# A change to a kernel

A Trainium2 kernel in raw Bass. Each change is traced through the code before it is run; then its result is given, and at the end why.

## The inputs

From the reference program:

~~~python
D_MODEL = 1024
BATCH = 1
SEQ = 512
DEPTH = 2
DEC_BATCH = 1
DEC_SEQ = 64
PAST_LEN = 128
CHUNK = 64
N_A = DEPTH // 2
N_B = DEPTH - N_A
RET_HEADS = 4
RET_DK = D_MODEL // RET_HEADS
RET_DV = 2 * RET_DK
RET_V = RET_HEADS * RET_DV
FOX_HEADS = 16
FOX_DH = D_MODEL // FOX_HEADS
FOX_W = FOX_HEADS * FOX_DH
D_FF = 2816
Q_BLOCK = 128
ROPE_BASE = 10000.0
EPS = 1e-6
kernel_name = "yoco_retention_fox_macaron_stream"
_drawn_inputs = setup_inputs
def setup_inputs(seed: int = 0) -> dict:
    key = jax.random.key(seed)
    ks = jax.random.split(key, 24)
    nrm = lambda k, shape, scale: jax.random.normal(k, shape, jnp.float32) * scale
    gain = lambda k, shape: 1.0 + 0.05 * jax.random.normal(k, shape, jnp.float32)
    return {
        'x_prompt': nrm(ks[0], (BATCH, SEQ, D_MODEL), 1.0),
        'x_sample': nrm(ks[1], (DEC_BATCH, DEC_SEQ, D_MODEL), 1.0),
        'state_ret': nrm(ks[2], (N_A, DEC_BATCH, RET_HEADS, RET_DK, RET_DV), 0.1),
        'cache_k': nrm(ks[3], (DEC_BATCH, PAST_LEN, FOX_HEADS, FOX_DH), 1.0),
        'cache_v': nrm(ks[4], (DEC_BATCH, PAST_LEN, FOX_HEADS, FOX_DH), 1.0),
        'cache_logf': jax.nn.log_sigmoid(3.0 + nrm(ks[5], (DEC_BATCH, PAST_LEN, FOX_HEADS), 1.0)),
        'ffn1_g': gain(ks[6], (DEPTH, D_MODEL)),
        'ffn1_w_in': nrm(ks[7], (DEPTH, D_MODEL, 2 * D_FF), D_MODEL ** -0.5),
        'ffn1_w_out': nrm(ks[8], (DEPTH, D_FF, D_MODEL), D_FF ** -0.5),
        'mix_g': gain(ks[9], (DEPTH, D_MODEL)),
        'ffn2_g': gain(ks[10], (DEPTH, D_MODEL)),
        'ffn2_w_in': nrm(ks[11], (DEPTH, D_MODEL, 2 * D_FF), D_MODEL ** -0.5),
        'ffn2_w_out': nrm(ks[12], (DEPTH, D_FF, D_MODEL), D_FF ** -0.5),
        'ret_w_in': nrm(ks[13], (N_A, D_MODEL, 2 * D_MODEL + 2 * RET_V), D_MODEL ** -0.5),
        'ret_gn_g': gain(ks[14], (N_A, RET_V)),
        'ret_w_out': nrm(ks[15], (N_A, RET_V, D_MODEL), RET_V ** -0.5),
        'kv_g': gain(ks[16], (D_MODEL,)),
        'fox_w_kvf': nrm(ks[17], (D_MODEL, 2 * FOX_W + FOX_HEADS), D_MODEL ** -0.5),
        'fox_b_f': jnp.linspace(1.0, 5.0, FOX_HEADS, dtype=jnp.float32) + nrm(ks[18], (FOX_HEADS,), 0.1),
        'fox_w_q': nrm(ks[19], (N_B, D_MODEL, FOX_W), D_MODEL ** -0.5),
        'fox_w_out': nrm(ks[20], (N_B, FOX_W, D_MODEL), FOX_W ** -0.5),
        'final_g': gain(ks[21], (D_MODEL,)),
    }
def setup_inputs(seed=0):
    import zlib
    import numpy as np
    out = dict(_drawn_inputs(seed))
    spreads = {}
    factors = {'state_ret': 6.378, 'cache_logf': 4.347}
    for name, (base, spread) in spreads.items():
        noise = np.random.default_rng([zlib.crc32(name.encode()), seed]).standard_normal(out[name].shape)
        drawn = base * np.exp(spread * noise) if base else spread * noise
        out[name] = __import__('jax').numpy.asarray(drawn.astype(out[name].dtype))
    for name, factor in factors.items():
        out[name] = (out[name] * factor).astype(out[name].dtype)
    return out
~~~

## The kernel

This version passes the check below. Parts that the changes do not touch are left out, as marked.

~~~python
from contextlib import ExitStack
import numpy as np
import concourse.bass as bass
from concourse import mybir
F32 = mybir.dt.float32
F32R = mybir.dt.float32r
BF16 = mybir.dt.bfloat16
I32 = mybir.dt.int32
ALU = mybir.AluOpType
ACT = mybir.ActivationFunctionType
AX_X = mybir.AxisListType.X
P = 128
D = 1024
KD = D // P
TP, TS = 512, 64
T = TP + TS
TA = 288
CUTS = ((0, TA), (TA, T))
PAST = 128
# ... lines 20 to 25 left out
FOX_HEADS = 16
PAIRS = FOX_HEADS // 2
EPS = 1e-6
RAW, SPLIT = 4, 2
DEEP = 4
SPREAD_AT = 5
TAIL_STEPS = 13
KMAX = 12
TT = 5
# ... lines 35 to 45 stand in the diff
O_BANK = [7, 4, 6, 5, 7]
SP_BANK, SN_BANK = (4, 6), (5, 7)
OWN_FILL = {3: 0, 4: 1, 5: 2, 7: 3}
TAIL_DVE, TAIL_ACT, TAIL_ORDER = (0, 1, 4), (2, 3), (0, 2, 1, 3, 4)
GN_STEPS = 2 * TT + 3 + 3 * 3
PAIR_LOADS = 8
# ... lines 52 to 55 left out
C_COS, C_SIN, C_ID, C_TRI, C_TRIS = 0, T, 2 * T, 2 * T + P, 2 * T + 2 * P
C_QDEC = C_TRIS + TS
C_KDEC = C_QDEC + HEADS * TS
# ... lines 59 to 62 left out
def constant_tables():
    pos = np.concatenate([np.arange(TP), PAST + np.arange(TS)]).astype(np.float32)
# ... lines 65 to 85 left out
def encoder(nc, A, O):
    sections = []
    def ffn_sections(name):
        for part, (_, n) in enumerate(FF_PARTS):
# ... lines 90 to 98 left out
    first, units_of, blocks, following, at = {}, {}, {}, {}, 0
    for n, (name, units, kt) in enumerate(sections):
        assert units % 4 == 0
        first[name], units_of[name], blocks[name] = at, units, kt
# ... lines 103 to 119 left out
    with ExitStack() as ctx:
        def sem(name):
            return ctx.enter_context(nc.semaphore(name))
        base = nc.sbuf_base + (-nc.sbuf_base) % 64
        place = {"fixed": base}
        def sb(region, name, shape, dt=F32):
            size = int(np.prod(shape[1:])) * mybir.dt.size(dt)
            off = place[region]
            place[region] = off + size + (-size) % 32
            assert place[region] <= nc.sbuf_usable_end, (name, place[region])
            return nc.alloc_sbuf_tensor_at(name, list(shape), dt, offset=off)
        h = sb("fixed", "h", [P, KD, T])
        xh = sb("fixed", "xh", [P, KD, T], F32R)
        xl = sb("fixed", "xl", [P, KD, T], F32R)
        raw = sb("fixed", "raw", [P, RAW, KMAX, P])
        wh = sb("fixed", "wh", [P, SPLIT, KMAX, P], F32R)
        wl = sb("fixed", "wl", [P, SPLIT, KMAX, P], F32R)
# ... lines 137 to 145 left out
        idb = sb("fixed", "idb", [P, P], BF16)
        trib = sb("fixed", "trib", [P, P], BF16)
        trisb = sb("fixed", "trisb", [P, TS], BF16)
        scrap = sb("fixed", "scrap", [P, 1])
        ident = const[:, C_ID:C_ID + P]
# ... lines 151 to 191 left out
        cumf = sb("kv", "cumf", [FOX_HEADS, T + PAST])
        ones_row = sb("kv", "ones_row", [FOX_HEADS, TP])
        clf = sb("kv", "clf", [P, FOX_HEADS])
        ftok = sb("kv", "ftok", [P, TT, FOX_HEADS])
        qT = sb("fox", "qT", [P, 4, T])
        kTp = sb("fox", "kTp", [P, 2, T])
        kTc = sb("fox", "kTc", [P, PAIRS, P])
        vp = sb("fox", "vp", [P, 2, 6, P])
        bias = sb("fox", "bias", [P, 2, 2, TP])
# ... lines 201 to 229 stand in the diff
        ytok = sb("tail", "ytok", [P, TT, D])
        yT = sb("tail", "yT", [P, 2, T])
        sq7 = sb("tail", "sq7", [P, T])
        tv, ty, tn = [sb("tail", n, [P, TT]) for n in ("tv", "ty", "tn")]
        ps = ctx.enter_context(nc.psum_tensor("ps", [P, 8, 512], F32))
        def unit_psum(s, ring=2):
            return pair_psum(2 * (s % ring))
        def pair_psum(bank):
            end = 512 * (bank + 1)
            return ps[:, :, :].rearrange("p b c -> p (b c)")[:, end - TA:end - TA + T]
        kT_dram = nc.dram_tensor("kT_scratch", (D, T), F32, kind="Internal").ap()
        cum_dram = nc.dram_tensor("cum_scratch", (FOX_HEADS, T + PAST), F32, kind="Internal").ap()
        raw_ready = [sem(f"raw_ready{i}") for i in range(RAW)]
        hi_ready = sem("hi_ready")
        lo_ready = sem("lo_ready")
        unit_done = sem("unit_done")
        taken = sem("taken")
# ... lines 247 to 315 left out
        pair_in = [sem(f"pair_in{i}") for i in range(2)]
# ... lines 317 to 319 left out
        qk_done = sem("qk_done")
        max_ready = sem("max_ready")
        exp_done = sem("exp_done")
        rinv_ready = sem("rinv_ready")
        p_ready = sem("p_ready")
        pt_done = sem("pt_done")
        first_copied = sem("first_copied")
        second_copied = sem("second_copied")
# ... lines 328 to 334 stand in the diff
        yt_done = sem("yt_done")
        ytok_ready = sem("ytok_ready")
        sq7_ready = sem("sq7_ready")
# ... lines 338 to 352 left out
        def _(sp):
            def load(u, s, src, kt):
                if not (isinstance(u, int) and u < RAW):
                    sp.wait_ge(lo_ready, u - RAW + 1)
                sp.dma_start(raw[:, s % RAW, 0:kt, :], src).then_inc(raw_ready[s % RAW], 16)
# ... lines 358 to 375 left out
            def x_half(n):
                c = slice(512 * n, 512 * n + 512)
                sp.dma_start(xtok[:, 0:4, c], A["x_prompt"][0].rearrange("(i p) d -> p i d", p=P)[:, :, c]).then_inc(x_in[n], 16)
                sp.dma_start(xtok[0:TS, 4, c], A["x_sample"][0][:, c]).then_inc(x_in[n], 16)
            first_w = tiles_of(A["ffn1_w_in"][0])
            sp.dma_start(const[:, C_ID:C_ID + P], A["tables"][:, C_ID:C_ID + P]).then_inc(ident_in, 16)
# ... lines 382 to 387 left out
            sp.dma_start(const[:, 0:C_ID], A["tables"][:, 0:C_ID]).then_inc(const_in, 16)
            sp.dma_start(const[:, C_TRI:C_ALL], A["tables"][:, C_TRI:C_ALL]).then_inc(const_in, 16)
# ... lines 390 to 392 left out
            def ret_in_loads(u0, hd):
                tiles = [c0 + w * hd + c for c0, w in ((0, 2), (KD, 2), (2 * KD, 4), (4 * KD, 4)) for c in range(w)]
# ... lines 395 to 411 left out
            for n in range(2):
                sp.wait_ge(kT_stored[n], 16 * KD // 2)
                sp.wait_ge(kv_stored[n], 32 * KD)
            sp.wait_ge(cum_stored, 16)
            sp.wait_ge(unit_done, first["q"])
# ... lines 417 to 421 left out
            def pair(t, b):
                got = pair_in[b]
                sp.dma_start(kTp[:, b, :], new_keys[t]).then_inc(got, 16)
                for e in range(2):
                    sp.dma_start(bias[:, b, e, :], sums[t][e:e + 1, 0:TP].to_broadcast((P, TP))).then_inc(got, 16)
                    sp.dma_start(bias_s[TS * e:TS * e + TS, b, :],
                                 sums[t][e:e + 1, TP:].to_broadcast((TS, PAST + TS))).then_inc(got, 16)
                sp.dma_start(vp[:, b, 0:4, :], prompt_values[t]).then_inc(got, 16)
                sp.dma_start(vp[0:TS, b, 4, :], sample_values[t]).then_inc(got, 16)
                sp.dma_start(vp[:, b, 5, :], old_values[t]).then_inc(got, 16)
            sp.dma_start(ckp[:, :, :], A["cache_k"][0].rearrange("n (t e) d -> n t (e d)", e=2)).then_inc(ck_in, 16)
# ... lines 433 to 435 left out
            for t in range(PAIRS):
                if t < 4:
                    load(first["q"] + 4 + t, t, q_w[4 + t], KD)
# ... lines 439 to 445 stand in the diff
            ffn(A["ffn2_w_in"][1], A["ffn2_w_out"][1], "ffn2_1")
            for n, t in enumerate(TAIL_ORDER):
                sp.wait_ge(*((y_dve, TAIL_DVE.index(t) + 1) if t in TAIL_DVE else (y_act, TAIL_ACT.index(t) + 1)))
                out = O["y_prompt"][0, P * t:P * t + P, :] if t < 4 else O["y_sample"][0]
                sp.dma_start(out, ytok[0:ROWS[t], t, :]).then_inc(y_stored, 16)
            sp.wait_ge(y_stored, 16 * TT)
        def split_hi(act, u, q, s, kt):
            act.wait_ge(raw_ready[s], 16 * q + 16)
            if not (isinstance(u, int) and u < SPLIT):
                act.wait_ge(unit_done, u - SPLIT + 1)
            nc.scalar.copy(wh[:, s % SPLIT, 0:kt, :], raw[:, s, 0:kt, :]).then_inc(hi_ready, 1)
        def split_lo(dve, u, q, s, kt):
            dve.wait_ge(hi_ready, u + 1)
            nc.vector.tensor_tensor(wl[:, s % SPLIT, 0:kt, :], raw[:, s, 0:kt, :],
                                    wh[:, s % SPLIT, 0:kt, :].bitcast(F32), ALU.subtract).then_inc(lo_ready, 1)
# ... lines 461 to 482 left out
        def _(act):
# ... lines 484 to 488 left out
            def ffn(name, gain):
                for part, (j0, n) in enumerate(FF_PARTS):
                    u0, u1 = first[f"{name}_in{part}"], first[f"{name}_out{part}"]
                    def take_in(i, s):
                        act.wait_ge(taken, u0 + 4 * i + s + 1)
                        if s % 2 == 0:
                            nc.scalar.activation(silu[:, s // 2, :], gate[:, s // 2, :], ACT.Silu).then_inc(silu_ready, 1)
                        else:
                            nc.scalar.copy(acth[:, 2 * i + s // 2, :], prod[:, s // 2, :]).then_inc(act_hi, 1)
# ... lines 498 to 535 left out
            def head(hd):
# ... lines 537 to 539 left out
                def values(t):
                    act.wait_ge(vt_done, TT * hd + t + 1)
                    nc.scalar.copy(vtok[0:ROWS[t], t, :], ps[0:ROWS[t], 4 + t % 2, :]).then_inc(vtok_ready, 1)
# ... lines 543 to 545 left out
                def rows(t):
# ... lines 547 to 571 left out
                for c in range(2):
                    act.wait_ge(sp_done, 2 * hd + c + 1)
                    nc.scalar.copy(sp_out[:, c, :], ps[:, SP_BANK[c], :]).then_inc(sp_copied, 1)
                ahead(beside(hd, 6))
                ahead(beside(hd, 7))
                for f in range(4):
                    act.wait_ge(ogt_ready, 8 * hd + 2 * f + 2)
                    act.wait_ge(unit_done, beside(hd, 7) + 1)
                    nc.scalar.copy(ogh[:, f, :], ogt[:, f, :]).then_inc(ogh_ready, 1)
            for hd in range(HEADS):
                head(hd)
            for n in range(KD):
                u = RET_O[HEADS - 1] + n
                split_hi(act, u + 2, (u + 2) // 4, (u + 2) % 4, ret_blocks(u + 2))
                act.wait_ge(taken, u + 1)
# ... lines 587 to 589 left out
            def take_kv(n0):
                def take(i, s):
                    n = n0 + 4 * i + s
                    if n == 3:
                        act.wait_ge(fwp_ready, 2)
                        nc.scalar.copy(fwh[:, :, :], fwp[:, :, :]).then_inc(fwh_ready, 1)
# ... lines 596 to 601 left out
                    nc.scalar.copy(kvtok[:, s % 2, 0:4, :], ps[:, 4 + 2 * (s % 2), :]
                                   .rearrange("p (i d) -> p i d", i=4)).then_inc(kvtok_ready, 1)
                    nc.scalar.copy(kvtok[0:TS, s % 2, 4, :], ps[0:TS, 5 + 2 * (s % 2), 0:P]).then_inc(kvtok_ready, 1)
# ... lines 605 to 616 left out
                split_hi(act, u, u // 4, u % 4, KD)
            def cached_keys(n):
                act.wait_ge(ckt_done, n + 1)
# ... lines 620 to 673 stand in the diff
                if n < APART:
                    x_tile(n, G_FFN2 + KD)
            section(act, "fox_out", split_hi, take_fox)
# ... lines 677 to 688 left out
        def _(dve):
            n_x, n_norm, n_newton = [0], [0], [0]
            def x_tile(j, gain):
                n_x[0] += 1
                dve.wait_ge(xhi_ready, n_x[0])
                nc.vector.scalar_tensor_tensor(xl[:, j, :], h[:, j, :], gains[:, gain + j:gain + j + 1],
                                               xh[:, j, :].bitcast(F32), ALU.mult, ALU.subtract).then_inc(x_ready, 1)
            def make_rstd(bank=4):
# ... lines 697 to 702 left out
                nc.vector.tensor_scalar(nv[0:TS, 4:5], ps[0:TS, bank, 4:5], 1.0 / D, EPS, ALU.mult, ALU.add).then_inc(newton, 1)
# ... lines 704 to 715 left out
                nc.vector.tensor_copy(rstd[:, :], pair_psum(bank)).then_inc(rstd_ready, 1)
                dve.wait_ge(rstd_ready, n_norm[0])
            def take_h(u, s, j, scale, gain, ring=2):
                dve.wait_ge(unit_done, u + 1)
                nc.vector.scalar_tensor_tensor(h[:, j, :], unit_psum(s, ring), scale, h[:, j, :],
                                               ALU.mult, ALU.add).then_inc(taken, 1)
# ... lines 722 to 776 left out
            def head(hd):
                u0 = RET_P[hd]
                def take_own(hd, u, s):
                    def scaled(out, factor):
# ... lines 781 to 815 left out
                def keys(t):
                    dve.wait_ge(kt_done, TT * hd + t + 1)
                    at = C_KDEC + TT * hd + t
# ... lines 819 to 828 left out
                def gated(f):
                    at = G_GN + 4 * hd + f
# ... lines 831 to 951 left out
            def take_kv(u0, n0):
                def take(i, s):
# ... lines 954 to 970 left out
                    nc.vector.tensor_tensor(kvt[:, s % 2, :], unit_psum(s), rstd[:, :], ALU.mult) \
                        .then_inc(taken, 1)
# ... lines 973 to 983 left out
            def take_q(n, place):
                dve.wait_ge(unit_done, first["q"] + n + 1)
                nc.vector.scalar_tensor_tensor(qT[:, n % 4, :], place, (D // FOX_HEADS) ** -0.5,
                                               rstd[:, :], ALU.mult, ALU.mult).then_inc(taken, 1)
            def biased(out, scores, b, top):
                nc.vector.tensor_tensor_reduce(out=out, in0=scores, in1=b, scale=-1.0, scalar=MOST, op0=ALU.add,
# ... lines 990 to 1057 stand in the diff
            section(dve, "fox_out", split_lo, take_fox)
            for n in range(APART, KD):
                x_tile(n, G_FFN2 + KD)
            nc.vector.memset(tv[:, :], 1.0).then_inc(tail_step, 1)
# ... lines 1062 to 1072 left out
            for _ in range(3):
# ... lines 1074 to 1082 left out
        def _(pool):
# ... lines 1084 to 1107 left out
            def h_taken(u0):
                return lambda j: pool.wait_ge(taken, u0 + j + 1)
# ... lines 1110 to 1137 left out
            def decayed_queries(hd):
# ... lines 1139 to 1141 left out
                for c in range(2):
                    at = C_QDEC + TS * hd
# ... lines 1144 to 1200 left out
        def _(pe):
            def product(out, terms, start, stop):
                for n, (w, x) in enumerate(terms):
                    for a, z in CUTS:
                        mm = nc.tensor.matmul(out[:, a:z], w, x[:, a:z],
                                              start=start and n == 0, stop=stop and n == len(terms) - 1)
                return mm
            def tile(m, k):
                return m(k) if callable(m) else m[:, k, :]
            def unit(u, s, kt, mh, ml, before_block=None, ring=2, behind=None):
                pe.wait_ge(lo_ready, u + 1)
                behind = ring if behind is None else behind
                if not (isinstance(u, int) and u < behind):
                    pe.wait_ge(taken, u - behind + 1)
                for k in range(kt):
                    if before_block is not None:
                        before_block(k)
                    b = s % SPLIT
                    mm = product(unit_psum(s, ring), ((wl[:, b, k, :], tile(mh, k)), (wh[:, b, k, :], tile(ml, k)),
                                                (wh[:, b, k, :], tile(mh, k))), k == 0, k == kt - 1)
                mm.then_inc(unit_done, 1)
# ... lines 1222 to 1305 left out
            def head(hd):
# ... lines 1307 to 1309 left out
                def fill(n):
                    u = beside(hd, n)
                    if u is not None and ret_blocks(u) == KD:
                        unit(u, u % 4, KD, xh, xl)
                    elif u is not None:
                        output(u - RET_O[hd - 1], hd - 1)
# ... lines 1316 to 1329 left out
                def scores(t):
                    bank = S_BANK_RET[t]
                    if t == 4:
                        pe.wait_ge(sT_ready, TT * hd + 1)
                    else:
                        pe.wait_ge(vtok_ready if bank < 6 else ktok_ready, TT * hd + (5 if bank % 2 == 0 else 4))
                    out, rows, cols = (ps[:, bank, 0:TP - P * t], slice(P * t, P * t + P), slice(P * t, TP)) if t < 4 else \
                        (ps[0:TS, bank, 0:TS], slice(TP, T), slice(TP, T))
                    for c in range(2):
                        mm = nc.tensor.matmul(out, qk[:, 2 + c, rows], qk[:, c, cols], start=c == 0, stop=c == 1)
                    mm.then_inc(s_done, 1)
                def rows(i):
                    pe.wait_ge(sT_ready, TT * hd + i + 2)
                    for t in range(i + 1):
                        c0 = STOFF[t] + P * (i - t)
# ... lines 1345 to 1419 left out
            def by_token(n, s):
                pe.wait_ge(taken, first["k"] + n + 1)
# ... lines 1422 to 1444 left out
            for s in range(4):
                unit(u0 + KD + s, s, KD, xh, xl)
                if s == 0:
                    pe.wait_ge(gate_step, 3)
                    for t in range(TT):
                        r = ROWS[t]
                        mm = nc.tensor.transpose(ps[0:r, 4, FOX_HEADS * t:FOX_HEADS * (t + 1)], lz[:, P * t:P * t + r],
                                                 ident[0:FOX_HEADS, 0:FOX_HEADS])
                    mm.then_inc(zt_done, 1)
                if s == 1:
# ... lines 1455 to 1457 left out
                    nc.tensor.transpose(ps[0:FOX_HEADS, 7, 0:PAST], clf[:, :], ident)
                    for t in range(TT):
                        r = ROWS[t]
                        out = ps[0:FOX_HEADS, 6, P * t:P * t + P] if t < 4 else ps[0:FOX_HEADS, 7, PAST:PAST + TS]
                        mm = nc.tensor.transpose(out, ftok[0:r, t, :], ident[0:r, 0:r])
# ... lines 1463 to 1466 left out
            for s in range(4):
                unit(u0 + KD + 4 + s, s, KD, xh, xl)
                by_token(KD + 3 + s, (s - 1) % 4)
            by_token(2 * KD - 1, 3)
# ... lines 1471 to 1564 stand in the diff
            unit(QU + 1, 1, KD, xh, xl, spread_rstd)
            pe.wait_ge(ck_in, 16)
            for n in range(2):
                for t in range(4):
# ... lines 1569 to 1612 stand in the diff
        "fox_b_f", "fox_w_q", "fox_w_out", "final_g"]
_OUTS = [("y_prompt", (1, TP, D)), ("y_sample", (1, TS, D)), ("state_ret_prompt", (1, 1, HEADS, DK, DV)),
         ("k_prompt", (1, TP, FOX_HEADS, 64)), ("v_prompt", (1, TP, FOX_HEADS, 64)), ("logf_prompt", (1, TP, FOX_HEADS)),
         ("state_ret_sample", (1, 1, HEADS, DK, DV)), ("k_sample", (1, TS, FOX_HEADS, 64)),
         ("v_sample", (1, TS, FOX_HEADS, 64)), ("logf_sample", (1, TS, FOX_HEADS))]
def kernel(**inputs):
# ... lines 1619 to 1624 left out
    ins = {name: nc.dram_tensor(f"in_{name}", a.shape, mybir.dt.from_np(a.dtype), kind="ExternalInput").ap()
           for name, a in arrays.items()}
    outs = {name: nc.dram_tensor(f"out_{name}", shape, F32, kind="ExternalOutput").ap() for name, shape in _OUTS}
    encoder(nc, ins, outs)
    r = _run(nc, [{f"in_{name}": a for name, a in arrays.items()}], core_ids=[0])
    return tuple(r.results[0][f"out_{name}"] for name, _ in _OUTS)
~~~

## The check

Each version is built for the chip and then run in the instruction-level simulator with its race detector on. The run must end, and the outputs must be finite and agree with the reference within bounds. A version can fail by a data race, a semaphore race, a deadlock, NaN or inf, wrong values, a read of memory that it has not written, or a refusal by the build. The simulator fills memory that was never written with NaN and refuses most reads of bytes that still belong to an earlier tile.

## Change 1, to the kernel above

~~~diff
--- before.py
+++ after.py
@@ -35,11 +35,17 @@
 ROWS = [P, P, P, P, TS]
 KEYS = [128 * (i + 1) for i in range(4)]
 SOFF = [0, 128, 384, 768]
-S_TILES = (3, 2, 0, 1)
-S_GROUP = {3: 0, 2: 1, 0: 1, 1: 2}
-S_PLACE = {3: (2, 0), 2: (3, 0), 0: (3, 384), 1: (4, 0)}
-PT_BLOCKS = (((3, 0), (3, 1), (3, 2), (3, 3)), ((2, 0), (2, 1), (2, 2), (0, 0)), ((1, 0), (1, 1)))
-PT_COLUMN = {ij: 512 * n + P * m for n, blocks in enumerate(PT_BLOCKS) for m, ij in enumerate(blocks)}
+S_TILES = ((3, 2, 0, 1), (1, 3, 2, 0))
+S_SCORED = ({3: 1, 2: 2, 0: 2, 1: 3}, {1: 3, 3: 4, 2: 5, 0: 5})
+S_PLACE = ({3: (2, 0), 2: (3, 0), 0: (3, 384), 1: (6, 0)}, {3: (4, 0), 2: (5, 0), 0: (5, 384), 1: (6, 256)})
+S_ORDER = ((0, 3), (1, 3), (0, 2), (1, 1), (0, 0), (1, 2), (0, 1), (1, 0))
+MASK_ORDER = ((0, 3), (0, 2), (0, 0), (0, 1), (1, 1), (1, 3), (1, 2), (1, 0))
+MASK_SIGNALS = ((0, 3), (0, 0), (1, 1), (1, 3), (1, 0))
+S_BEHIND = ((0, 0), (1, 0), (0, 1))
+PTOFF = [0, 512, 1024, 896]
+PT_BLOCKS = (((0, 0), (1, 0), (2, 0), (3, 0)), ((1, 1), (2, 1), (3, 1), (3, 3)), ((2, 2), (3, 2)))
+PT_PLACE = (((2, 0), (3, 0), (6, 0)), ((4, 0), (5, 0), (6, 256)))
+FILL = ((2, 2, 2, 2),) * 5 + ((2, 1, 1, 1), (1, 1, 1, 0), (2, 2, 2, 1))
 APART = 6
 STOFF = [0, 512, 896, 1152]
 S_BANK_RET = [5, 7, 4, 6, 5]
@@ -201,29 +207,21 @@
         bias_s = sb("fox", "bias_s", [P, 2, PAST + TS])
         sc = sb("fox", "sc", [P, 2, 1280])
         sc_s = sb("fox", "sc_s", [P, PAST + TS])
-        pt = sb("fox", "pt", [P, 1280])
+        pt = sb("fox", "pt", [P, 2, 1280])
         pts = sb("fox", "pts", [P, 2, P])
-        osb = sb("fox", "osb", [P, 4, P])
         foxh = sb("fox", "foxh", [P, APART, T], F32R)
         place["fox_early"] = place["fox"]
         foxl = sb("fox", "foxl", [P, APART, T], F32R)
         ckp = sb("fox_early", "ckp", [P, PAIRS, P])
         nmx = sb("fox", "nmx", [P, 9])
-        rsum = sb("fox", "rsum", [P, 2, 9])
+        rsum = sb("fox", "rsum", [P, 9])
         rinv = sb("fox", "rinv", [P, 9])
-        turns = []
-        for t in range(PAIRS):
-            turns += [("first", t, 0), ("second", t, 0)] + ([("out", t - 1, 0)] if t else []) + [("third", t, 0)]
-            turns += [("first", t, 1), ("second", t, 1), ("third", t, 1), ("sample", t, 0), ("sample_out", t, 0)]
-        turns.append(("out", PAIRS - 1, 0))
-        def turn_bank(kind, t, e=0):
-            return 5 + turns.index((kind, t, e)) % 2
-        def turns_by(kind, t, e=0):
-            return sum(k != "sample_out" for k, _, _ in turns[:turns.index((kind, t, e)) + 1])
         def fox_hi(t):
             return foxh[:, t, :] if t < APART else xh[:, t, :]
         def fox_lo(t):
             return foxl[:, t, :] if t < APART else xl[:, t, :]
+        def sample_out(t):
+            return ps[:, 7, 192:192 + TS] if t < PAIRS - 1 else ps[:, 4, 0:TS]
         xtok = sb("io", "xtok", [P, TT, D])
         grow = sb("io", "grow", [G_ALL, P])
         sqx = sb("io", "sqx", [P, KD // 2, T])
@@ -328,7 +326,6 @@
         third_copied = sem("third_copied")
         pts_copied = sem("pts_copied")
         av_done = sem("av_done")
-        osb_ready = sem("osb_ready")
         foxh_ready = sem("foxh_ready")
         fox_ready = sem("fox_ready")
         y_ready = sem("y_ready")
@@ -439,7 +436,7 @@
                 else:
                     load(first["fox_out"] + t - 4, t - 4, out_w[t - 4], KD)
                 if t + 2 < PAIRS:
-                    sp.wait_ge(av_done, 3 * (t + 1))
+                    sp.wait_ge(av_done, 2 * (t + 1))
                     pair(t + 2, t % 2)
             for s in range(4):
                 load(first["fox_out"] + 4 + s, s, out_w[4 + s], KD)
@@ -620,54 +617,52 @@
                 nc.scalar.copy(kTc[:, 4 * n:4 * n + 4, :], ps[:, 6 + n, :].rearrange("p (t n) -> p t n", t=4)) \
                     .then_inc(kTc_ready, 1)
             def exp_head(t, e):
-                for n, i in enumerate(S_TILES):
+                for n, i in enumerate(S_TILES[e]):
                     act.wait_ge(max_ready, 9 * t + 4 * e + n + 1)
                     p = sc[:, e, SOFF[i]:SOFF[i] + KEYS[i]]
                     nc.scalar.activation(p, p, ACT.Exp, bias=nmx[:, 4 * e + i:4 * e + i + 1], scale=-1.0,
-                                         accum_out=rsum[:, t % 2, 4 * e + i:4 * e + i + 1]).then_inc(exp_done, 1)
+                                         accum_out=rsum[:, 4 * e + i:4 * e + i + 1]).then_inc(exp_done, 1)
             def exp_sample(t):
                 act.wait_ge(max_ready, 9 * t + 9)
                 nc.scalar.activation(sc_s[:, :], sc_s[:, :], ACT.Exp, bias=nmx[:, 8:9], scale=-1.0,
-                                     accum_out=rsum[:, t % 2, 8:9]).then_inc(exp_done, 1)
+                                     accum_out=rsum[:, 8:9]).then_inc(exp_done, 1)
             def copy_first(t, e):
-                act.wait_ge(pt_done, turns_by("first", t, e))
-                nc.scalar.copy(pt[:, 0:512], ps[:, turn_bank("first", t, e), :]).then_inc(first_copied, 1)
+                act.wait_ge(pt_done, 7 * t + 3 * e + 1)
+                nc.scalar.copy(pt[:, e, 0:512], ps[:, PT_PLACE[e][0][0], :]).then_inc(first_copied, 1)
             def copy_third(t, e):
-                act.wait_ge(pt_done, turns_by("third", t, e))
-                nc.scalar.copy(pt[:, 1024:1280], ps[:, turn_bank("third", t, e), 0:256]).then_inc(third_copied, 1)
+                bank, c0 = PT_PLACE[e][2]
+                act.wait_ge(pt_done, 7 * t + 3 * e + 3)
+                nc.scalar.copy(pt[:, e, 1024:1280], ps[:, bank, c0:c0 + 256]).then_inc(third_copied, 1)
             def copy_sample(t):
-                act.wait_ge(pt_done, turns_by("sample", t))
-                bank = turn_bank("sample", t)
-                nc.scalar.copy(pts[:, 0, :], ps[:, bank, 0:P]).then_inc(pts_copied, 1)
-                nc.scalar.copy(pts[0:TS, 1, :], ps[0:TS, bank, P:2 * P]).then_inc(pts_copied, 1)
+                act.wait_ge(pt_done, 7 * t + 7)
+                nc.scalar.copy(pts[:, 0, :], ps[:, 7, 256:256 + P]).then_inc(pts_copied, 1)
+                nc.scalar.copy(pts[0:TS, 1, :], ps[0:TS, 7, 256 + P:512]).then_inc(pts_copied, 1)
+            def prompt_hi(t):
+                act.wait_ge(av_done, 2 * t + 1)
+                nc.scalar.copy(fox_hi(t)[:, 0:TP], ps[:, 7, :]).then_inc(foxh_ready, 1)
             def sample_hi(t):
-                act.wait_ge(av_done, 3 * t + 3)
-                nc.scalar.copy(fox_hi(t)[:, TP:T], ps[:, turn_bank("sample_out", t), 0:TS]).then_inc(foxh_ready, 1)
-            def prompt_hi(t):
-                act.wait_ge(pt_done, turns_by("out", t))
-                nc.scalar.copy(fox_hi(t)[:, 0:TP], ps[:, turn_bank("out", t), :]).then_inc(foxh_ready, 1)
+                act.wait_ge(av_done, 2 * t + 2)
+                nc.scalar.copy(fox_hi(t)[:, TP:T], sample_out(t)).then_inc(foxh_ready, 1)
             ahead(first["q"] + 2)
             cached_keys(0)
             cached_keys(1)
-            exp_head(0, 0)
             for t in range(PAIRS):
+                exp_head(t, 0)
+                if t:
+                    prompt_hi(t - 1)
+                exp_head(t, 1)
                 if t:
                     sample_hi(t - 1)
-                exp_head(t, 1)
                 exp_sample(t)
                 copy_first(t, 0)
+                copy_third(t, 0)
                 if t < PAIRS - 1:
                     ahead(first["q"] + t + 3)
-                if t:
-                    prompt_hi(t - 1)
-                copy_third(t, 0)
-                if t < PAIRS - 1:
-                    exp_head(t + 1, 0)
                 copy_first(t, 1)
                 copy_third(t, 1)
                 copy_sample(t)
+            prompt_hi(PAIRS - 1)
             sample_hi(PAIRS - 1)
-            prompt_hi(PAIRS - 1)
             def take_fox(i, s):
                 n = 4 * i + s
                 act.wait_ge(taken, first["fox_out"] + n + 1)
@@ -990,68 +985,64 @@
                                                op1=ALU.min, accum_out=top).then_inc(max_ready, 1)
             def max_head(t, e):
                 dve.wait_ge(pair_in[t % 2], 16 * PAIR_LOADS * (t // 2 + 1))
-                if t:
-                    dve.wait_ge(pt_done, turns_by("third", t - 1, e))
-                for i in S_TILES:
-                    dve.wait_ge(qk_done, 6 * t + 3 * e + S_GROUP[i] + 1)
-                    bank, c0 = S_PLACE[i]
+                for i in S_TILES[e]:
+                    dve.wait_ge(qk_done, 6 * t + S_SCORED[e][i])
+                    bank, c0 = S_PLACE[e][i]
                     biased(sc[:, e, SOFF[i]:SOFF[i] + KEYS[i]], ps[:, bank, c0:c0 + KEYS[i]],
                            bias[:, t % 2, e, 0:KEYS[i]], nmx[:, 4 * e + i:4 * e + i + 1])
             def max_sample(t):
                 dve.wait_ge(qk_done, 6 * t + 6)
-                if t:
-                    dve.wait_ge(pt_done, turns_by("sample", t - 1))
-                biased(sc_s[:, :], ps[:, 4, 256:256 + PAST + TS], bias_s[:, t % 2, :], nmx[:, 8:9])
+                biased(sc_s[:, :], ps[:, 7, 0:PAST + TS], bias_s[:, t % 2, :], nmx[:, 8:9])
+            def normalise_head(t, e):
+                dve.wait_ge(exp_done, 9 * t + 4 * e + 4)
+                nc.vector.reciprocal(rinv[:, 4 * e:4 * e + 4], rsum[:, 4 * e:4 * e + 4]).then_inc(rinv_ready, 1)
+                dve.wait_ge(rinv_ready, 3 * t + e + 1)
+                for i in range(4):
+                    p = sc[:, e, SOFF[i]:SOFF[i] + KEYS[i]]
+                    scaled = nc.vector.tensor_scalar(p, p, rinv[:, 4 * e + i:4 * e + i + 1], None, ALU.mult)
+                scaled.then_inc(p_ready, 1)
             def normalise_sample(t):
                 dve.wait_ge(exp_done, 9 * t + 9)
-                nc.vector.reciprocal(rinv[:, 8:9], rsum[:, t % 2, 8:9]).then_inc(rinv_ready, 1)
-                dve.wait_ge(rinv_ready, 2 * t + 1)
+                nc.vector.reciprocal(rinv[:, 8:9], rsum[:, 8:9]).then_inc(rinv_ready, 1)
+                dve.wait_ge(rinv_ready, 3 * t + 3)
                 nc.vector.tensor_scalar(sc_s[:, :], sc_s[:, :], rinv[:, 8:9], None, ALU.mult).then_inc(p_ready, 1)
             def copy_second(t, e):
-                dve.wait_ge(pt_done, turns_by("second", t, e))
-                nc.vector.tensor_copy(pt[:, 512:1024], ps[:, turn_bank("second", t, e), :]).then_inc(second_copied, 1)
-            def scale_out(t):
-                dve.wait_ge(exp_done, 9 * t + 8)
-                nc.vector.reciprocal(rinv[:, 0:8], rsum[:, t % 2, 0:8]).then_inc(rinv_ready, 1)
-                dve.wait_ge(rinv_ready, 2 * t + 2)
-                dve.wait_ge(av_done, 3 * t + 2)
-                nc.vector.tensor_tensor(osb[:, :, :].rearrange("p i (e d) -> p i e d", e=2),
-                                        ps[:, 7, :].rearrange("p (i e d) -> p i e d", i=4, e=2),
-                                        rinv[:, 0:8].rearrange("p (e i) -> p i e", e=2).unsqueeze(3).to_broadcast((P, 4, 2, TS)),
-                                        ALU.mult).then_inc(osb_ready, 1)
+                dve.wait_ge(pt_done, 7 * t + 3 * e + 2)
+                nc.vector.tensor_copy(pt[:, e, 512:1024], ps[:, PT_PLACE[e][1][0], :]).then_inc(second_copied, 1)
+            def prompt_lo(t):
+                dve.wait_ge(foxh_ready, 2 * t + 1)
+                nc.vector.tensor_tensor(fox_lo(t)[:, 0:TP], ps[:, 7, :], fox_hi(t)[:, 0:TP].bitcast(F32),
+                                        ALU.subtract).then_inc(fox_ready, 1)
             def sample_lo(t):
-                dve.wait_ge(foxh_ready, 2 * t + 1)
-                nc.vector.tensor_tensor(fox_lo(t)[:, TP:T], ps[:, turn_bank("sample_out", t), 0:TS],
-                                        fox_hi(t)[:, TP:T].bitcast(F32), ALU.subtract).then_inc(fox_ready, 1)
-            def prompt_lo(t):
                 dve.wait_ge(foxh_ready, 2 * t + 2)
-                nc.vector.tensor_tensor(fox_lo(t)[:, 0:TP], ps[:, turn_bank("out", t), :],
-                                        fox_hi(t)[:, 0:TP].bitcast(F32), ALU.subtract).then_inc(fox_ready, 1)
+                nc.vector.tensor_tensor(fox_lo(t)[:, TP:T], sample_out(t), fox_hi(t)[:, TP:T].bitcast(F32),
+                                        ALU.subtract).then_inc(fox_ready, 1)
             u = first["q"]
             split_lo(dve, u + 2, None, 2, KD)
             make_rstd()
             take_q(0, pair_psum(0))
             take_q(1, pair_psum(2))
-            max_head(0, 0)
             for t in range(PAIRS):
+                max_head(t, 0)
+                max_head(t, 1)
+                if t:
+                    prompt_lo(t - 1)
+                normalise_head(t, 0)
+                max_sample(t)
+                normalise_head(t, 1)
                 if t:
                     sample_lo(t - 1)
-                max_head(t, 1)
-                max_sample(t)
                 copy_second(t, 0)
+                normalise_sample(t)
+                if t == 6:
+                    take_q(7, pair_psum(0))
+                copy_second(t, 1)
                 if t < PAIRS - 1:
                     split_lo(dve, u + t + 3, None, (t + 3) % 4, KD)
-                if t:
-                    prompt_lo(t - 1)
-                if t < PAIRS - 1:
-                    max_head(t + 1, 0)
-                normalise_sample(t)
-                copy_second(t, 1)
-                if t + 2 < PAIRS:
+                if t < 5:
                     take_q(t + 2, pair_psum(0))
-                scale_out(t)
+            prompt_lo(PAIRS - 1)
             sample_lo(PAIRS - 1)
-            prompt_lo(PAIRS - 1)
             def take_fox(i, s):
                 n = 4 * i + s
                 take_h(first["fox_out"] + n, s, n, 1.0, G_FFN2 + KD if n < APART else None)
@@ -1471,94 +1462,87 @@
             pe.wait_ge(kvtok_ready, 4 * KD)
             ffn("ffn1_1", norm=False)
             QU = first["q"]
-            def query_blocks(n, k0):
-                u = QU + n
-                if k0 == 0:
-                    pe.wait_ge(lo_ready, u + 1)
-                    pe.wait_ge(taken, u)
-                for k in range(k0, k0 + 2):
-                    b = u % SPLIT
-                    mm = product(pair_psum(0), ((wl[:, b, k, :], xh[:, k, :]), (wh[:, b, k, :], xl[:, k, :]),
-                                                (wh[:, b, k, :], xh[:, k, :])), k == 0, k == KD - 1)
-                if k == KD - 1:
+            def blocks_of(u, bank, mh, ml, k0, k1):
+                b = u % SPLIT
+                for k in range(k0, k1):
+                    mm = product(pair_psum(bank), ((wl[:, b, k, :], tile(mh, k)), (wh[:, b, k, :], tile(ml, k)),
+                                                   (wh[:, b, k, :], tile(mh, k))), k == 0, k == KD - 1)
+                if k1 == KD:
                     mm.then_inc(unit_done, 1)
-            def scores(t, e):
-                b, r = t % 2, slice(TS * e, TS * e + TS)
-                for g, tiles in enumerate(((3,), (2, 0), (1,))):
-                    if e:
-                        pe.wait_ge(max_ready, 9 * t + (1, 3, 4)[g])
-                    elif t:
-                        pe.wait_ge(max_ready, 9 * t - 5 + (1, 3, 5)[g])
-                    for i in tiles:
-                        bank, c0 = S_PLACE[i]
-                        out = ps[:, bank, c0:c0 + KEYS[i]]
-                        nc.tensor.matmul(out, qT[r, t % 4, P * i:P * i + P], kTp[r, b, 0:KEYS[i]], start=True, stop=False)
-                        mm = nc.tensor.matmul(out[:, KEYS[i] - P:], idb[:, :], trib[:, :], start=False, stop=True)
-                    if e and g == 2:
-                        for f in range(2):
-                            r = slice(TS * f, TS * f + TS)
-                            nc.tensor.matmul(ps[r, 4, 256:256 + PAST], qT[r, t % 4, TP:T], kTc[r, t, :], start=True, stop=True)
-                            out = ps[r, 4, 256 + PAST:256 + PAST + TS]
-                            nc.tensor.matmul(out, qT[r, t % 4, TP:T], kTp[r, b, TP:T], start=True, stop=False)
-                            mm = nc.tensor.matmul(out, idb[r, r], trisb[r, :], start=False, stop=True)
-                    mm.then_inc(qk_done, 1)
-            def turn_free(kind, t, e=0):
-                at = turns.index((kind, t, e))
-                if at < 2:
-                    return
-                kind, t, e = turns[at - 2]
-                if kind == "first":
-                    pe.wait_ge(first_copied, 2 * t + e + 1)
-                elif kind == "second":
-                    pe.wait_ge(second_copied, 2 * t + e + 1)
-                elif kind == "third":
-                    pe.wait_ge(third_copied, 2 * t + e + 1)
-                elif kind == "sample":
-                    pe.wait_ge(pts_copied, 2 * t + 2)
-                elif kind == "sample_out":
-                    pe.wait_ge(fox_ready, 2 * t + 1)
-                else:
-                    pe.wait_ge(fox_ready, 2 * t + 2)
-            def turn_weights(n, t, e):
-                kind = ("first", "second", "third")[n]
-                turn_free(kind, t, e)
-                pe.wait_ge(exp_done, 9 * t + 4 * e + (1, 3, 4)[n])
-                for m, (i, j) in enumerate(PT_BLOCKS[n]):
-                    mm = nc.tensor.transpose(ps[:, turn_bank(kind, t, e), P * m:P * m + P],
-                                             sc[:, e, SOFF[i] + P * j:SOFF[i] + P * j + P], ident)
-                mm.then_inc(pt_done, 1)
+            n_fill = [2 * KD]
+            def fill(t, slot):
+                for _ in range(FILL[t][slot]):
+                    n, k = divmod(n_fill[0], KD)
+                    n_fill[0] += 1
+                    if k == 0:
+                        pe.wait_ge(lo_ready, QU + n + 1)
+                        pe.wait_ge(taken, QU + n)
+                    if n < PAIRS:
+                        blocks_of(QU + n, 0, xh, xl, k, k + 1)
+                    else:
+                        pe.wait_ge(fox_ready, 2 * k + 2)
+                        blocks_of(QU + n, 0, fox_hi, fox_lo, k, k + 1)
+            def scores(t):
+                b = t % 2
+                pe.wait_ge(pair_in[b], 16 * PAIR_LOADS * (t // 2 + 1))
+                if t:
+                    pe.wait_ge(first_copied, 2 * t)
+                    pe.wait_ge(second_copied, 2 * t)
+                    pe.wait_ge(third_copied, 2 * t)
+                for e, i in S_ORDER:
+                    r = slice(TS * e, TS * e + TS)
+                    bank, c0 = S_PLACE[e][i]
+                    nc.tensor.matmul(ps[:, bank, c0:c0 + KEYS[i]], qT[r, t % 4, P * i:P * i + P], kTp[r, b, 0:KEYS[i]],
+                                     start=(e, i) not in S_BEHIND, stop=False)
+                for e, i in MASK_ORDER:
+                    bank, c0 = S_PLACE[e][i]
+                    mm = nc.tensor.matmul(ps[:, bank, c0 + KEYS[i] - P:c0 + KEYS[i]], idb[:, :], trib[:, :], start=False, stop=True)
+                    if (e, i) in MASK_SIGNALS:
+                        mm.then_inc(qk_done, 1)
+            def scores_sample(t):
+                b = t % 2
+                rows = [slice(TS * e, TS * e + TS) for e in range(2)]
+                for r in rows:
+                    nc.tensor.matmul(ps[r, 7, 0:PAST], qT[r, t % 4, TP:T], kTc[r, t, :], start=True, stop=True)
+                for r in rows:
+                    nc.tensor.matmul(ps[r, 7, PAST:PAST + TS], qT[r, t % 4, TP:T], kTp[r, b, TP:T], start=True, stop=False)
+                for r in rows:
+                    mm = nc.tensor.matmul(ps[r, 7, PAST:PAST + TS], idb[r, r], trisb[r, :], start=False, stop=True)
+                mm.then_inc(qk_done, 1)
+            def turn_weights(t, e):
+                pe.wait_ge(p_ready, 3 * t + e + 1)
+                for n, blocks_n in enumerate(PT_BLOCKS):
+                    bank, c0 = PT_PLACE[e][n]
+                    if n == 2 and e:
+                        pe.wait_ge(third_copied, 2 * t + 1)
+                    for m, (i, j) in enumerate(blocks_n):
+                        mm = nc.tensor.transpose(ps[:, bank, c0 + P * m:c0 + P * m + P],
+                                                 sc[:, e, SOFF[i] + P * j:SOFF[i] + P * j + P], ident)
+                    mm.then_inc(pt_done, 1)
             def turn_sample(t):
-                turn_free("sample", t)
-                pe.wait_ge(p_ready, t + 1)
-                bank = turn_bank("sample", t)
-                nc.tensor.transpose(ps[:, bank, 0:P], sc_s[:, 0:PAST], ident)
-                nc.tensor.transpose(ps[0:TS, bank, P:2 * P], sc_s[:, PAST:], ident).then_inc(pt_done, 1)
-            def turn_out(t):
-                turn_free("out", t)
-                pe.wait_ge(osb_ready, t + 1)
-                for i in range(4):
-                    mm = nc.tensor.transpose(ps[:, turn_bank("out", t), P * i:P * i + P], osb[:, i, :], ident)
-                mm.then_inc(pt_done, 1)
-            def values(t, e):
-                c = slice(TS * e, TS * e + TS)
-                if t and not e:
-                    pe.wait_ge(osb_ready, t)
-                pe.wait_ge(pair_in[t % 2], 16 * PAIR_LOADS * (t // 2 + 1))
-                for i in S_TILES:
-                    pe.wait_ge((first_copied, second_copied, third_copied)[S_GROUP[i]], 2 * t + e + 1)
-                    for j in range(i + 1):
-                        c0 = PT_COLUMN[i, j]
-                        mm = nc.tensor.matmul(ps[:, 7, P * i + TS * e:P * i + TS * e + TS], pt[:, c0:c0 + P],
-                                              vp[:, t % 2, j, c], start=j == 0, stop=j == i)
+                pe.wait_ge(p_ready, 3 * t + 3)
+                if t:
+                    pe.wait_ge(fox_ready, 2 * t)
+                nc.tensor.transpose(ps[:, 7, 256:256 + P], sc_s[:, 0:PAST], ident)
+                nc.tensor.transpose(ps[0:TS, 7, 256 + P:512], sc_s[:, PAST:], ident).then_inc(pt_done, 1)
+            def values(t):
+                pe.wait_ge(pts_copied, 2 * t + 2)
+                pe.wait_ge(first_copied, 2 * t + 2)
+                pe.wait_ge(second_copied, 2 * t + 2)
+                pe.wait_ge(third_copied, 2 * t + 2)
+                for j in range(4):
+                    for e in range(2):
+                        c = slice(TS * e, TS * e + TS)
+                        mm = nc.tensor.matmul(ps[c, 7, P * j:TP], vp[:, t % 2, j, c],
+                                              pt[:, e, PTOFF[j]:PTOFF[j] + TP - P * j], start=j == 0, stop=j == 3)
                 mm.then_inc(av_done, 1)
             def values_sample(t):
-                turn_free("sample_out", t)
-                pe.wait_ge(pts_copied, 2 * t + 2)
-                bank = turn_bank("sample_out", t)
-                for e in range(2):
-                    c = slice(TS * e, TS * e + TS)
-                    nc.tensor.matmul(ps[c, bank, 0:TS], vp[:, t % 2, 5, c], pts[:, 0, c], start=True, stop=False)
-                    mm = nc.tensor.matmul(ps[c, bank, 0:TS], vp[0:TS, t % 2, 4, c], pts[0:TS, 1, c], start=False, stop=True)
+                out = sample_out(t)
+                heads = [slice(TS * e, TS * e + TS) for e in range(2)]
+                for c in heads:
+                    nc.tensor.matmul(out[c, :], vp[:, t % 2, 5, c], pts[:, 0, c], start=True, stop=False)
+                for c in heads:
+                    mm = nc.tensor.matmul(out[c, :], vp[0:TS, t % 2, 4, c], pts[0:TS, 1, c], start=False, stop=True)
                 mm.then_inc(av_done, 1)
             unit(QU, 0, KD, xh, xl, x_arrives())
             sum_partitions()
@@ -1569,44 +1553,34 @@
                     mm = nc.tensor.transpose(ps[:, 6 + n, P * t:P * t + P], ckp[:, 4 * n + t, :], ident)
                 mm.then_inc(ckt_done, 1)
             pe.wait_ge(masks_ready, 3)
-            pe.wait_ge(taken, QU + 2)
-            pe.wait_ge(pair_in[0], 16 * PAIR_LOADS)
-            scores(0, 0)
+            fill(0, 0)
             pe.wait_ge(kTc_ready, 2)
             for t in range(PAIRS):
-                scores(t, 1)
-                turn_weights(0, t, 0)
-                turn_weights(1, t, 0)
-                if t + 2 < PAIRS:
-                    query_blocks(t + 2, 0)
+                pe.wait_ge(taken, QU + max(t + 1, 2))
+                scores(t)
                 if t:
-                    turn_out(t - 1)
-                turn_weights(2, t, 0)
-                if t + 2 < PAIRS:
-                    query_blocks(t + 2, 2)
-                values(t, 0)
-                if t < PAIRS - 1:
-                    pe.wait_ge(taken, QU + t + 2)
-                    pe.wait_ge(pair_in[(t + 1) % 2], 16 * PAIR_LOADS * ((t + 1) // 2 + 1))
-                    scores(t + 1, 0)
-                turn_weights(0, t, 1)
-                turn_weights(1, t, 1)
-                if t + 2 < PAIRS:
-                    query_blocks(t + 2, 4)
-                turn_weights(2, t, 1)
+                    values(t - 1)
+                    fill(t, 0)
+                    pe.wait_ge(fox_ready, 2 * t - 1)
+                    values_sample(t - 1)
+                scores_sample(t)
+                fill(t, 1)
+                turn_weights(t, 0)
+                fill(t, 2)
+                turn_weights(t, 1)
+                fill(t, 3)
                 turn_sample(t)
-                if t + 2 < PAIRS:
-                    query_blocks(t + 2, 6)
-                values(t, 1)
-                values_sample(t)
-            def out_arrives(k):
-                if k == 2:
-                    turn_out(PAIRS - 1)
-                pe.wait_ge(fox_ready, 2 * k + 2)
             FU = first["fox_out"]
-            pe.wait_ge(taken, FU)
-            for n in range(KD):
-                unit(FU + n, n % 4, KD, fox_hi, fox_lo, out_arrives if n == 0 else None)
+            pe.wait_ge(lo_ready, FU + 2)
+            blocks_of(FU + 1, 2, fox_hi, fox_lo, 0, 3)
+            values(PAIRS - 1)
+            values_sample(PAIRS - 1)
+            blocks_of(FU + 1, 2, fox_hi, fox_lo, 3, 5)
+            pe.wait_ge(fox_ready, 2 * PAIRS)
+            blocks_of(FU, 0, fox_hi, fox_lo, KD - 1, KD)
+            blocks_of(FU + 1, 2, fox_hi, fox_lo, 5, KD)
+            for n in range(2, KD):
+                unit(FU + n, n % 4, KD, fox_hi, fox_lo)
             ffn("ffn2_1")
 _INS = ["x_prompt", "x_sample", "state_ret", "cache_k", "cache_v", "cache_logf", "ffn1_g", "ffn1_w_in", "ffn1_w_out",
         "mix_g", "ffn2_g", "ffn2_w_in", "ffn2_w_out", "ret_w_in", "ret_gn_g", "ret_w_out", "kv_g", "fox_w_kvf",
~~~

### Trace

1. The diff, hunk by hunk.
 - Constants: score tiles move to banks 2 to 6, with `S_ORDER`, `MASK_ORDER`, `S_BEHIND`, `PTOFF` and `FILL`.
 - Buffers: `pt` becomes [P,2,1280], `rsum` becomes [P,9], and `osb` and `turns` go. `sample_out` is bank 7 columns 192:256, or bank 4 for the last pair.
 - SP: `av_done` is now counted two per pair.
 - ACT: new copy order, with `pt_done` at seven per pair.
 - DVE: `normalise_head` replaces `scale_out`, and `rinv_ready` and `p_ready` count three per pair.
 - PE: `blocks_of`, `fill`, split `scores`/`scores_sample`, transposed `values`, and a new end section.

2. Accumulation flags. `S_ORDER` starts (0,3) in bank 2, (1,3) in bank 4, (0,2) in bank 3, (1,1) in bank 6 and (1,2) in bank 5. The three `S_BEHIND` tiles, (0,0) in 3, (0,1) in 6 and (1,0) in 5, come later with start false. By the Trainium skill's PSUM page, a starting matmul clears the whole bank's bits, so these tiles overwrite clear columns and the masks then add. Bank 6 is shared by two row tiles, but (1,2), on the same rows as (1,1), stands between (1,1) and (0,1). The values are sound.

3. `qk_done`. The signals fall after (0,3), (0,0), (1,1), (1,3) and (1,0), and the sample is the sixth. Bank 3 is complete at 2, bank 6 at 3, bank 4 at 4 and bank 5 at 5, which matches `S_SCORED`. DVE therefore reads only finished banks. `exp_head` uses the same tile order as `max_head`, so `max_ready` 9t+4e+n+1 names the right tile.

4. Transposed weights. The `PT_BLOCKS` columns are 0:512 for j=0, 512:896 for j=1, 896:1024 for (3,3), and 1024:1280 for (2,2),(3,2). `PTOFF` = 0, 512, 1024, 896 with widths 512, 384, 256, 128 agrees. The output `ps[c, 7, P*j:TP]` accumulates over j, starting with the full 512. The two heads use different quadrants. Shapes close.

5. Are `sc`, `nmx`, `rsum` and `pt` reused safely after their waits went? `max_head(t+1)` waits on `qk_done` from `scores(t+1)`, which waited for all three copies at 2t+2, so the transposes of pair t are over. ACT rewrites `rsum` only after `max_ready` of t+1, later in DVE order than the reciprocals. `copy_first(t+1)` waits for a transpose issued after `values(t)`. All close.

6. Fill counts. `n_fill` begins at 16. Trips 0 to 4 do units 2 to 6, trip 5 does five blocks of unit 7, and trip 6 does three, ending in slot 2. Trip 7 does seven blocks of `FU`. Unit 3 at t=1 needs `taken` QU+3, given by `take_q(2)` at the end of t=0. At t=6 `take_q(7)` follows `normalise_sample(6)`, and unit 7 ends before `turn_weights(6,1)`, so no cycle forms. `scores(7)` needs QU+8, which arrives. `split_lo` at t=5 and t=6 supplies FU and FU+1.

7. Does `prompt_hi(6)` overwrite `xh[:,6,:]` too early? It waits `av_done` 13, from `values(6)` in trip 7, after unit 7 has finished. For FU, k=6 waits `fox_ready` 14, made by `sample_lo(6)` in DVE trip 7 before `normalise_sample(7)`. This closes.

8. The end. `blocks_of(FU+1, 2, ...)` writes banks 2 and 3 with no copy wait of its own. `turn_weights(7,1)` waited `third_copied` 15, after `copy_first(7,0)` in ACT order. `turn_sample(7)` waited `p_ready` 24, after `copy_second(7,0)` in DVE order. Both banks are free. The last sample output uses bank 4, already copied by `first_copied` 16. FU signals `unit_done` before FU+1.

9. Bank 7 in a middle trip, t=3. `values(2)` writes all of it, and `fox_ready` 5 covers `prompt_hi(2)` and `prompt_lo(2)` before `values_sample(2)` writes 192:256. The next PE call is `scores_sample(3)`, writing 0:192 of the same bank on partitions 0-127. What holds it back from readers of 192:256? It contains no wait. ACT's `sample_hi(2)` waits only `act.wait_ge(av_done, 2 * t + 2)`, that is 6, which `values_sample(2)` itself delivers. ACT's previous work, `exp_head(3,1)`, needs `max_ready` up to 35, all given before `prompt_lo(2)`. So nothing orders ACT's read against PE's six matmuls in bank 7.

10. Could the order come indirectly? `sample_lo(2)` on DVE follows `max_sample(3)`, which waited `qk_done` 24, so DVE is safe against PE. ACT has no wait on `qk_done` or on `max_ready` 36 before `sample_hi(2)`; `exp_sample(3)` comes after it. The bytes are disjoint, but the Trainium skill's PSUM page says a collision goes by bank and quadrant, and disjoint columns do not help. Elsewhere the change does guard this case: `third_copied` 2t+1 protects the other half of bank 6, and `fox_ready` 2t protects bank 7 before `turn_sample`.

11. How near are the two in time? After `prompt_hi`, ACT runs four exponentials while DVE does `prompt_lo` and PE then does four short matmuls and the sample scores. PE may finish first on a typical schedule, so a check of actual overlap could stay silent, while a check by ordering would report it. First possible trip: t=1.

12. Weighing. Counts, values, lifetimes and progress close. The one open place is bank 7, where `sample_hi(t-1)` meets `scores_sample(t)` and `max_sample(t)` with no ordering. An overlap in time there is possible rather than certain on every schedule, and the bytes never overlap. The forecast is a PSUM bank conflict, with a substantial remaining chance that the run passes.

Verdict before the run: it fails with a data race (chance of passing: 42 in 100).

### Result

The version failed with a data race.

~~~text
PsumBankConflict: PSUM bank conflict (core 0): PE WRITE(ps) and the earlier PE WRITE(ps) both use PSUM bank 6, partitions 0-31, and nothing orders them: the earlier instruction is PE instruction #14011 and engine PE is only synchronized with PE instructions through #13995. PSUM collision: two Tensor Engine matmuls from different row tiles (stationary operands at SBUF partitions 64 and 0, tiling mode 64x128) write the same PSUM bank quadrant (partitions 0-127 and 0-127) without ordering. The PE array runs different row tiles of one tiling mode concurrently; on trn2 this is NRT error 1004 (PSUM_COLLISION) at 4 or more fp32 columns per matmul and silently wrong sums at 1-2 columns.
Prior Instruction I-17841 :  PE Matmult out=[dt.float32@ps_set+3328:[[4096, 128], [1, 256]]] in=[dt.float32@kTp_114_set+73728:[[1152, 64], [1, 256]], dt.float32@qT_113_set+147584:[[2304, 64], [1, 128]]] start_tensor_calc=True stop_tensor_calc=False tile_size=(64, 128) tile_position=(64, 0) 
Current Instruction I-17844 :  PE Matmult out=[dt.float32@ps_set+3072:[[4096, 128], [1, 256]]] in=[dt.float32@kTp_114_set:[[1152, 64], [1, 256]], dt.float32@qT_113_set+128:[[2304, 64], [1, 128]]] start_tensor_calc=False stop_tensor_calc=False tile_size=(64, 128) tile_position=(0, 0) 
~~~

## Trying a fix

Prior I-17841 writes bank 6 from column 256 with rows 64 to 127: tile (1,1). Current I-17844 writes bank 6 from column 0 with rows 0 to 63: tile (0,1). `S_ORDER` issues (0,0) and (1,2) between them, but no wait; PE is synchronized only through #13995, before #14011. The new `S_PLACE` shares bank 6 between heads. The scores fill banks 2 to 6 (2 x 1280 columns), so a wait on (1,1) is needed. Step 2's argument orders only one row tile. The same slip stands in bank 7: `values_sample(t - 1)` writes partitions 64-127 from rows 0-63, `scores_sample(t)` from rows 64-127. Waiting there for `fox_ready` 2t also orders the read by `sample_hi` from steps 9 and 10; `sample_lo` must then precede `max_sample`, or they deadlock.

~~~diff
--- before.py
+++ after.py
@@ -328,4 +328,5 @@
         av_done = sem("av_done")
         foxh_ready = sem("foxh_ready")
+        shared_scored = sem("shared_scored")
         fox_ready = sem("fox_ready")
         y_ready = sem("y_ready")
@@ -1029,8 +1030,8 @@
                     prompt_lo(t - 1)
                 normalise_head(t, 0)
+                if t:
+                    sample_lo(t - 1)
                 max_sample(t)
                 normalise_head(t, 1)
-                if t:
-                    sample_lo(t - 1)
                 copy_second(t, 0)
                 normalise_sample(t)
@@ -1493,6 +1494,10 @@
                     r = slice(TS * e, TS * e + TS)
                     bank, c0 = S_PLACE[e][i]
-                    nc.tensor.matmul(ps[:, bank, c0:c0 + KEYS[i]], qT[r, t % 4, P * i:P * i + P], kTp[r, b, 0:KEYS[i]],
-                                     start=(e, i) not in S_BEHIND, stop=False)
+                    if (e, i) == (0, 1):
+                        pe.wait_ge(shared_scored, t + 1)
+                    mm = nc.tensor.matmul(ps[:, bank, c0:c0 + KEYS[i]], qT[r, t % 4, P * i:P * i + P], kTp[r, b, 0:KEYS[i]],
+                                          start=(e, i) not in S_BEHIND, stop=False)
+                    if (e, i) == (1, 1):
+                        mm.then_inc(shared_scored, 1)
                 for e, i in MASK_ORDER:
                     bank, c0 = S_PLACE[e][i]
@@ -1501,4 +1506,6 @@
                         mm.then_inc(qk_done, 1)
             def scores_sample(t):
+                if t:
+                    pe.wait_ge(fox_ready, 2 * t)
                 b = t % 2
                 rows = [slice(TS * e, TS * e + TS) for e in range(2)]
~~~

The (1,1) matmul gives one count per trip and (0,1) waits for t+1, so bank 6 is ordered. `fox_ready` 2t follows `sample_hi` and `av_done` 2t, closing both bank 7 cases. `sample_lo(t-1)` needs only work that precedes `scores_sample(t)`, so no cycle forms, and the counts of `fox_ready`, `rinv_ready` and `p_ready` keep their order. The new semaphore takes the place of `osb_ready`. The remaining risk is a further fault that the first hid, perhaps near left-out lines. Chance of passing: 83 in 100.

The patched version stopped with an error in the simulator.

~~~text
RuntimeError: I-17849: start=False matmul into ps outside an open accumulation group in that PSUM bank (none started, already stopped, or the data belongs to another group): missing start=True?
~~~

### A second try, on top of the first

The first fault is gone: the run passes the row-tile report. A second one that it hid now shows. The message gives only I-17849. The earlier report put (0,1) at I-17844; if the added wait takes a number, I-17845 is (0,1), I-17846 is (1,0), and the masks begin at I-17847: (0,3), (0,2), (0,0). I-17849 is then likely the mask of (0,0). In bank 3, (0,2) opens the group and (0,0) joins it by `S_BEHIND`. The mask of (0,2) carries `stop=True` and closes it, so the mask of (0,0) adds outside an open group. Banks 6 and 5 repeat the slip at (1,1) and (1,0). The change's mask line stops every tile. Only each bank's last mask may stop: (0,3), (0,0), (1,1), (1,3), (1,0), exactly `MASK_SIGNALS`.

~~~diff
--- before.py
+++ after.py
@@ -1502,5 +1502,6 @@
                 for e, i in MASK_ORDER:
                     bank, c0 = S_PLACE[e][i]
-                    mm = nc.tensor.matmul(ps[:, bank, c0 + KEYS[i] - P:c0 + KEYS[i]], idb[:, :], trib[:, :], start=False, stop=True)
+                    mm = nc.tensor.matmul(ps[:, bank, c0 + KEYS[i] - P:c0 + KEYS[i]], idb[:, :], trib[:, :], start=False,
+                                          stop=(e, i) in MASK_SIGNALS)
                     if (e, i) in MASK_SIGNALS:
                         mm.then_inc(qk_done, 1)
~~~

Each of banks 2 to 6 now has one start, on its first score tile, and one stop, on its last mask; DVE reads only after that mask's `qk_done`. Values, counts and order stay as they were. The risk is elsewhere: `values`, `scores_sample` and `values_sample` keep two heads' groups open in one bank, in different quadrants. The Trainium skill's PSUM page calls these independent, but a tracker by whole bank would stop there. Later trips have also not run yet. Chance of passing: 76 in 100.

The patched version passed the check.

The run confirms that the patched version passes; it was not run on a chip. The wait on `shared_scored` cures the bank 6 fault and gives up the overlap of (1,1) with (0,1). The stop flags change only what the check tracks. The first try's "so a wait on (1,1) is needed" is too wide: an explicit drain between the two would serve too. The bank 7 wait, untested alone, holds `scores_sample` behind `sample_lo`.

## Why change 1 failed

The rule is in the message and in the Trainium skill's PSUM page, which agree: different row tiles of one tiling mode may not write one bank × quadrant unordered, whichever columns they use. The passing kernel scored one head per `scores(t, e)`, with `pe.wait_ge(max_ready, ...)` between heads and a full-row mask matmul after each tile.

The second fault's rule comes from its message: in this kernel a matmul with `start=False` has to fall inside an open group of its bank. Before the change each score tile had its own `start=True`, and its mask closed it before the next tile began. The PSUM page says that the closing flag has no observable effect on trn2, so that fault is one of the check.

A chip could be harmed by the first: the page records error 1004 for such pairs from 4 fp32 columns when they meet, and these have 256; whether these two meet in time, with two matmuls issued between them, is not shown. This kernel was not run on one.

The trace in hindsight. The outcome was reached by a wrong cause. Step 2 had the deciding pair in hand and dropped it: "but (1,2), on the same rows as (1,1), stands between (1,1) and (0,1)". That matmul uses row tile 64 and orders nothing for row tile 0. Step 2 also let the stop flags of the masks pass, at which the first patch stopped. Step 12 is false in "The one open place is bank 7": bank 6 is open too, and the checker stopped on a fixed PE order with no wait in it. Its "possible rather than certain" speaks of an overlap in time in bank 7 alone; the bank 6 report rests, as the message puts it, on "nothing orders them", whatever the timing between engines.

The bank 7 doubt of steps 9 and 10 stands by the code: `sample_hi` waits only for `av_done`, while `scores_sample` and `max_sample` are unordered with it. No message confirms or refutes it, and no run tested it alone. The patched version lacks it, since `scores_sample(t)` there waits for `fox_ready` 2t. That wait also orders the two row tiles of `values_sample(t - 1)` and `scores_sample(t)` in bank 7, a pair that steps 9 and 10 do not name.

To carry over. When score matmuls with 64-row operands at partitions 0 and 64 are reordered or moved between banks, list for each PSUM bank and quadrant the row tiles that write it, and require real ordering between different ones of one tiling mode; a matmul on one of the same row tiles in between is not that ordering. Where tiles of one bank come to share a start, this check wants the stop only on the last matmul of that group.
